# A change to a kernel

A Trainium2 kernel in raw Bass. Each change is traced through the code before it is run; then its result is given, and at the end why.

## The inputs

From the reference program:

~~~python
D_MODEL = 1024
BATCH = 1
SEQ = 512
DEPTH = 2
D_MIX = D_MODEL
CHUNK = 128
A_GROUPS = 4
A_WIDTH = D_MIX // 4
A_HEAD = A_WIDTH // A_GROUPS
B_GROUPS = 4
B_WIDTH = D_MIX // 4
CONV_W = 3
C_HEADS = 4
C_WIDTH = D_MIX // 2
C_HEAD = C_WIDTH // C_HEADS
ROPE_BASE = 10000.0
D_PROJ = 2 * A_WIDTH + 3 * B_WIDTH + 4 * C_WIDTH
D_FF = 2816
MACARON = 0.5
EPS = 1e-6
N_EVEN = (DEPTH + 1) // 2
N_ODD = DEPTH // 2
POOL_DIM = D_MODEL // 2
POOL_WINDOWS = (2, 4, 8, 16)
N_POOL_GROUPS = len(POOL_WINDOWS)
POOL_GROUP_DIM = POOL_DIM // N_POOL_GROUPS
MLA_HEADS = 8
QK_NOPE_DIM = 64
QK_ROPE_DIM = 32
QK_DIM = QK_NOPE_DIM + QK_ROPE_DIM
V_HEAD_DIM = 64
Q_LORA_RANK = 256
KV_LORA_RANK = 128
Q_BLOCK = 128
EVEN_IN_DIM = POOL_DIM + Q_LORA_RANK + KV_LORA_RANK + QK_ROPE_DIM
EVEN_MIX_DIM = POOL_DIM + MLA_HEADS * V_HEAD_DIM
LRU_WIDTH = D_MODEL
LRU_HEADS = 4
LRU_HEAD_DIM = LRU_WIDTH // LRU_HEADS
CONV_WIDTH = 4
LRU_C = 8.0
MEM_TOKENS = 256
MEM_HEADS = 4
RMS_EPS = 1e-6
def setup_inputs(seed=0):
    out = dict(first_inputs(seed))
    for name, value in second_inputs(seed + 1).items():
        if name != "x":
            out[name + "_2"] = value
    return out
def setup_inputs(seed=0):
    import zlib
    import numpy as np
    out = dict(_drawn_inputs(seed))
    spreads = {}
    factors = {'ev_norm_2': 4.138,
     'ev_pool_scale_2': 4.693,
     'ev_q_norm_2': 8.0,
     'ev_kv_norm_2': 8.0,
     'od_norm_2': 4.72,
     'od_b_rgate_2': 8.0,
     'od_b_igate_2': 8.0,
     'xa_norm_x_2': 8.0,
     'xa_norm_mem_2': 8.0,
     'ffn_norm_2': 3.138,
     'final_norm_2': 2.792}
    for name, (base, spread) in spreads.items():
        noise = np.random.default_rng([zlib.crc32(name.encode()), seed]).standard_normal(out[name].shape)
        drawn = base * np.exp(spread * noise) if base else spread * noise
        out[name] = __import__('jax').numpy.asarray(drawn.astype(out[name].dtype))
    for name, factor in factors.items():
        out[name] = (out[name] * factor).astype(out[name].dtype)
    return out
~~~

## The kernel

This version passes the check below. Parts that the changes do not touch are left out, as marked.

~~~python
from contextlib import ExitStack
import numpy as np
import concourse.bass as bass
from concourse import mybir
F32 = mybir.dt.float32
F32R = mybir.dt.float32r
I32 = mybir.dt.int32
ALU = mybir.AluOpType
ACT = mybir.ActivationFunctionType
AX = mybir.AxisListType
P = 128
SEQ = 512
D = 1024
KD = D // P
NB = SEQ // P
# ... lines 16 to 18 left out
EPS = 1e-6
UNIT = KD * P
SLOTS = 4
AHEAD = 2
MEM = 256
# ... lines 24 to 28 left out
NOPE = 64
ROPE = 32
QK = NOPE + ROPE
XH = 4
LRU_HEADS = 4
LRU_C = 8.0
F_STAGE = (0, 2, 3, 5, 8, 11)
# ... lines 36 to 40 left out
def column_plan():
    layer = {}
    at = 0
# ... lines 44 to 49 left out
    at = 0
    for name, n in (("first", 8), ("final1", 8), ("qn", 2), ("kvn", 1), ("pool", 4), ("od", 8),
                    ("cw", 32), ("cb", 8), ("br", 8), ("bi", 8), ("lam", 8), ("xax", 16), ("xam", 16),
                    ("ffn", 16), ("final2", 8), ("freq", 1), ("sign", 1)):
# ... lines 54 to 58 left out
def unit_order():
# ... lines 60 to 67 left out
    def memory(a):
        for h in range(XH):
            out.extend((kind, a, h, j) for kind in ("xq", "xk", "xv") for j in range(2))
        out.extend(("xo", a, m) for m in range(KD))
# ... lines 72 to 91 left out
SHARED = {
# ... lines 93 to 108 left out
    "start_vector": "zero blocks gains",
}
SEMAPHORE = {event: name for name, events in SHARED.items() for event in events.split()}
class Signals:
# ... lines 113 to 119 left out
    def tick(self, name, *event, by=1):
        of = SEMAPHORE.get(name, name)
        self.counts[of] = self.counts.get(of, 0) + by
        self.values[(name, *event)] = self.counts[of]
        return self.handle(of), by
    def at(self, name, *event):
        return self.handle(SEMAPHORE.get(name, name)), self.known[(name, *event)] if self.known else 1
class Memory:
    def __init__(self, nc, ctx):
# ... lines 129 to 132 left out
        self.gxh, self.gxl = sb("gxh", KD * SEQ, F32R), sb("gxl", KD * SEQ, F32R)
        self.raw = [sb(f"raw{r}", UNIT) for r in range(SLOTS)]
        self.whi = [sb(f"whi{r}", UNIT, F32R) for r in range(SLOTS)]
        self.wlo = [sb(f"wlo{r}", UNIT, F32R) for r in range(SLOTS)]
        self.R, self.acc = sb("R", SEQ), sb("acc", SEQ)
        self.sq, self.xs, self.sd = sb("sq", SEQ), sb("xs", SEQ), sb("sd", SEQ)
        self.ones, self.ident = sb("ones", P), sb("ident", P)
        self.lcols = [sb(f"lcol{l}", LCOL["all"]) for l in range(DEPTH)]
        self.rcol = sb("rcol", RCOL["all"])
# ... lines 142 to 147 stand in the diff
        self.m3 = self.mixer3_tiles()
    def sb(self, name, cols, dt=F32):
        return self.stack.enter_context(self.nc.sbuf_tensor(name, [P, cols], dt))
    def group(self, prefix, table):
        out = {}
        for name, cols, dt in table:
# ... lines 154 to 205 left out
    def rc(self, name, j=0, n=1):
        return self.rcol[:, RCOL[name] + j:RCOL[name] + j + n]
    def lc(self, l, name, j=0, n=1):
        return self.lcols[l][:, LCOL[name] + j:LCOL[name] + j + n]
def seq(t, k, n=SEQ):
    return t[:, k * n:(k + 1) * n]
def gain_after(M, i):
    if i == -1:
        return lambda m: M.rc("first", m)
    for l in range(DEPTH):
        if i == F_STAGE[2 * l]:
# ... lines 217 to 219 left out
        if i == F_STAGE[2 * l + 1]:
            return lambda m: M.lc(l, "next", m)
    name, at = {6: ("xax", 0), 7: ("ffn", 0), 8: ("od", 0), 9: ("xax", 8), 10: ("ffn", 8), 11: ("final2", 0)}[i]
    return lambda m: M.rc(name, at + m)
LENS = [SEQ - P * i for i in range(NB)]
OFFS = [sum(LENS[:i]) for i in range(NB)]
# ... lines 226 to 229 left out
def tensor_program(pe, S, M):
    bank = M.bank
    holds = {}
    ring = [0]
    def claim(b, *emptied):
        if b in holds:
            pe.wait_ge(*S.at(*holds[b]))
        holds[b] = emptied
        return bank[b]
    def next_bank(*emptied):
        ring[0] += 1
        return claim((ring[0] - 1) % 4, *emptied)
    def unit(key, out, pairs, first=True, last=True, arrive=None):
# ... lines 243 to 251 left out
        for k, (h, l) in enumerate(pairs):
            mm = pe.matmul(out, seq(lo, k, P), h, start=False, stop=last and k == len(pairs) - 1)
        mm.then_inc(*S.tick("used", u))
    gx = [(seq(M.gxh, k), seq(M.gxl, k)) for k in range(KD)]
# ... lines 256 to 261 left out
        return pe.matmul(out, lo[:, cols], h, start=False, stop=last)
    def open_unit(key):
        u = U[key]
        pe.wait_ge(*S.at("hi", u))
        pe.wait_ge(*S.at("lo", u))
        return u
    def total(emptied, of, n=SEQ):
# ... lines 269 to 276 stand in the diff
        per = len(keys) // KD
        for m in range(KD):
            b = next_bank("xs", i, m)
# ... lines 280 to 299 stand in the diff
        i, T = M1_STAGE[l], M.m1[l]
        for j in range(4):
            project(("m1", l, j), next_bank("ga", l, j)[:, :], i if j == 0 else None)
            if j == 0:
                norm(i)
                pe.wait_ge(*S.at("blocks"))
            if j == 2:
                for n in range(2):
                    b = claim(4 + n, "csq", l, n)
                    pe.wait_ge(*S.at("gelu", l, n))
                    pe.matmul(b[:, :], M.blocks[:, :], seq(T["vg"], n), start=True, stop=True).then_inc(
                        *S.tick("mean", l, n))
        for n in range(2):
            b = claim(4 + n, "vroot", l, n)
            pe.wait_ge(*S.at("csq", l, n))
            pe.matmul(b[:, :], M.blocks[:, :], seq(T["vtg"], n), start=True, stop=True).then_inc(*S.tick("var", l, n))
        def head_variance(h):
            b = claim(4, "hroot", l, h)
            pe.wait_ge(*S.at("rsq", l, h))
            pe.matmul(b[:, :], M.ones[:, :], T["rsq"][:, :], start=True, stop=True).then_inc(*S.tick("hvar", l, h))
        for h in range(C_HEADS):
# ... lines 321 to 325 left out
            b4 = claim(4, "vtok", l, h)
            pe.wait_ge(*S.at("vT", l, h))
            pe.wait_ge(*S.at("centring", l))
            for n in range(NB):
                mm = pe.matmul(seq(b4, n, P), seq(T["vT"], n, P), T["centring"][:, :], start=True, stop=True)
            mm.then_inc(*S.tick("vturn", l, h))
# ... lines 332 to 334 left out
            for n, (b, o) in enumerate(((5, 0), (6, 0), (7, 0), (7, 256))):
                if n < 3:
                    claim(b, "sm", l, h, min(n, 2) if n < 2 else 3)
                mm = pe.matmul(bank[b][:, o:o + LENS[n]], seq(T["kr"], n, P), T["qr"][:, n * P:SEQ], start=True, stop=True)
                if n != 2:
                    mm.then_inc(*S.tick("score1", l, h, n))
            b4 = claim(4, "ret", l, h)
            for n in range(NB):
                pe.wait_ge(*S.at("sm", l, h, n))
                mm = pe.matmul(b4[:, n * P:SEQ], seq(T["vtok"], n, P), T["sm"][:, OFFS[n]:OFFS[n] + LENS[n]],
                               start=n == 0, stop=n == NB - 1)
            mm.then_inc(*S.tick("inner", l, h))
        head_variance(C_HEADS - 1)
        for j in range(2):
            b = claim(6 + j, "vtg", l, j)
            pe.wait_ge(*S.at("vn", l, j))
            for n in range(NB):
                tr = pe.transpose(seq(b, n, P), T["vg"][:, j * SEQ + n * P:j * SEQ + (n + 1) * P], M.ident[:, :])
            tr.then_inc(*S.tick("gturn", l, j))
        pe.wait_ge(*S.at("ws", l))
        for j in range(2):
            b = claim(4 + j, "gbias", l, j)
            pe.wait_ge(*S.at("vtg", l, j))
            for k in range(2):
                for n in range(NB):
                    c = j * SEQ + n * P + k * 64
                    mm = pe.matmul(b[k * 64:k * 64 + 64, n * P:(n + 1) * P], T["vtg"][:, c:c + 64],
                                   seq(T["ws"], 2 * j + k, P), start=True, stop=True)
            mm.then_inc(*S.tick("gmix", l, j))
# ... lines 364 to 369 left out
    def mixer2():
        T = M.m2
        project(("m2", 0), next_bank("c", 2)[:, :], M2_STAGE)
        norm(M2_STAGE)
# ... lines 374 to 376 left out
        project(("m2", 4), claim(4, "ub", 0)[:, :])
        pe.wait_ge(*S.at("total", 2))
        total(("Rn", 0), seq(T["K"], 0)).then_inc(*S.tick("fsum"))
        project(("m2", 5), claim(5, "ub", 1)[:, :])
        project(("m2", 6), claim(6, "ub", 2)[:, :])
# ... lines 382 to 392 left out
        for n in range(NB):
# ... lines 394 to 398 left out
            mm = pe.matmul(b[:, :], T["cl2"][:, ts], M.whi[u % SLOTS][:, wide], start=False, stop=True)
            mm.then_inc(*S.tick("kv_up", MLA_HEADS + n) if n < NB - 1 else S.tick("used", u))
        u = open_unit(("poolw",))
        for j in range(4):
            b = next_bank("pool_lo", j)
            pe.wait_ge(*S.at("pooled", j))
            mm = product3(b[:, :], u, slice(j * P, (j + 1) * P), seq(T["yh"], j), seq(T["yl"], j), True, True)
        mm.then_inc(*S.tick("used", u))
        for j in (0, 1):
            pe.wait_ge(*S.at("latent", j))
        for half in range(2):
            u = open_unit(("qup", half))
            for e in range(4):
                b = next_bank(*(("rot_a", half), ("rot_b", half), ("qnope", half, 1), ("qnope", half, 3))[e])
                for k in range(2):
                    mm = product3(b[:, :], u, slice((2 * e + k) * P, (2 * e + k + 1) * P), T[f"ch{k}"][:, :],
                                  T[f"cl{k}"][:, :], k == 0, k == 1)
                mm.then_inc(*S.tick("q_up", half, e) if e < 3 else S.tick("used", u))
        b = claim(7, "off")
        pe.transpose(b[:, 0:P], M.causal[:, :], M.ident[:, :]).then_inc(*S.tick("turned_mask"))
# ... lines 419 to 436 left out
        def values(h):
# ... lines 438 to 440 left out
            for j in range(NB):
                pe.wait_ge(*S.at("pt2", h, j))
                mm = pe.matmul(b[0:64, j * P:SEQ], seq(T[f"Vs{n}"], j, NOPE),
                               T[f"pt{n}"][:, COL_AT[j]:COL_AT[j] + SEQ - j * P], start=j == 0, stop=j == NB - 1)
            mm.then_inc(*S.tick("pv2", h))
# ... lines 446 to 455 left out
    def memory(a):
        i, T = XA_STAGE[a], M.xa[a]
        norm(i)
        mp = [(seq(T["mh"], k, MEM), seq(T["ml"], k, MEM)) for k in range(KD)]
        def head_tiles(h):
# ... lines 461 to 465 left out
            if h % 2 == 0:
                pe.wait_ge(*S.at("macc", a))
                total(("mroot", a, h), M.acc[:, 0:MEM], MEM).then_inc(*S.tick("msum", a, h))
# ... lines 469 to 472 left out
            b = claim(6, "Vh", a, h)
            for j in range(2):
                pe.wait_ge(*S.at("VT", a, h, j))
            for s in range(2):
                for j in range(2):
                    tr = pe.transpose(seq(b, 2 * s + j, P), T["VT"][:, j * MEM + s * P:j * MEM + (s + 1) * P],
                                      M.ident[:, :])
            tr.then_inc(*S.tick("xvturn", a, h))
        def scores(h):
# ... lines 482 to 484 left out
            for n in range(NB):
                b = claim(4 + n // 2, "exp3", a, h, n + 1) if n % 2 == 0 else b
                for j in range(2):
                    mm = pe.matmul(seq(b, n % 2, MEM), T["Qh"][:, j * SEQ + n * P:j * SEQ + (n + 1) * P],
                                   seq(T["Kh"], j, MEM), start=j == 0, stop=j == 1)
                if n % 2:
                    mm.then_inc(*S.tick("score3", a, h, n // 2))
        def values(h):
            for n in range(NB):
                pe.wait_ge(*S.at("pn3", a, h, n))
            for s in range(2):
                b = claim(6 + s, "pt3", a, h, s)
                for n in range(NB):
                    tr = pe.transpose(seq(b, n, P), T[f"pr{h % 2}"][:, n * MEM + s * P:n * MEM + (s + 1) * P],
                                      M.ident[:, :])
                tr.then_inc(*S.tick("turn3", a, h, s))
            for j in range(2):
# ... lines 502 to 505 left out
                for s in range(2):
                    mm = pe.matmul(b[:, :], T[f"Vh{h % 2}"][:, s * MEM + j * P:s * MEM + (j + 1) * P], seq(T["pt"], s),
                                   start=s == 0, stop=s == 1)
                mm.then_inc(*S.tick("pv3", a, h, j))
# ... lines 510 to 516 left out
        residual(i, [("xo", a, m) for m in range(KD)], [(seq(T["yh"], k), seq(T["yl"], k)) for k in ALL_Y],
                 [("y3", a, k) for k in ALL_Y])
    def mixer3():
        T = M.m3
        def gate_products(h):
# ... lines 522 to 524 left out
            for o in range(4):
                b = claim(4 + o, "sig", h, o)
                for k in range(2):
                    mm = product3(b[:, :], u, slice((2 * o + k) * P, (2 * o + k + 1) * P), seq(T[f"xh{n}"], k),
                                  seq(T[f"xl{n}"], k), k == 0, k == 1)
            mm.then_inc(*S.tick("used", u))
        norm(M3_STAGE)
        for h in (0, 2):
            for e in range(2):
                for j in range(2):
                    project(("m3x", h + e, j), next_bank("xp", h + e, j)[:, :],
                            M3_STAGE if (h, e, j) == (0, 0, 0) else None)
            for e in range(2):
                gate_products(h + e)
                for j in range(2):
# ... lines 540 to 546 stand in the diff
        ffn(2 * l)
        mixer1(l)
        ffn(2 * l + 1)
    mixer2()
    memory(0)
    ffn(4)
# ... lines 553 to 559 stand in the diff
        if u >= NU:
            return
        r = u % SLOTS
        act.wait_ge(*S.at(f"loaded{r}", u))
        if u >= SLOTS:
            act.wait_ge(*S.at("used", u - SLOTS))
        act.activation(M.whi[r][:, :], M.raw[r][:, :], ACT.Copy).then_inc(*S.tick("hi", u))
    def ahead(key):
# ... lines 568 to 574 stand in the diff
        for m in range(KD):
            for j in range(per):
                ahead(keys[m * per + j])
            act.wait_ge(*S.at("xs", i, m))
            act.wait_ge(*S.at("acc", i, m - 1))
            act.activation(M.sq[:, :], M.xs[:, :], ACT.Square).then_inc(*S.tick("sq", i, m))
    def fresh():
        act.wait_ge(*S.at("rcol"))
        for m in range(KD):
# ... lines 584 to 592 stand in the diff
            ahead(("gate", f, m))
            if m == 0:
                root(i)
            ahead(("up", f, m))
            act.wait_ge(*S.at("a", f, m))
            if m:
# ... lines 599 to 601 left out
    def mixer1(l):
        i, T = M1_STAGE[l], M.m1[l]
        act.wait_ge(*S.at("gx", i - 1, KD - 1))
        for t, src in ((T["ct"], T_in["cos"]), (T["sn"], T_in["sin"]), (T["dk"], T_in["decay"]),
                       (T["ws"], T_in["ws"][l]), (T["bs"], T_in["bs"][l])):
            act.dma_start(t[:, :], src).then_inc(*S.tick("tables", l, by=16))
        for j in range(4):
            ahead(("m1", l, j))
            if j == 0:
                root(i)
# ... lines 612 to 614 left out
            if j == 2:
                for n in range(2):
                    act.wait_ge(*S.at("centred", l, n))
                    act.activation(seq(T["vtg"], n), seq(T["vg"], n), ACT.Square).then_inc(*S.tick("csq", l, n))
        for n in range(2):
            act.wait_ge(*S.at("var", l, n))
            act.activation((T["kr"], T["qr"])[n][:, :], bank[4 + n][:, :], ACT.Sqrt, bias=EPS, scale=1.0 / 64).then_inc(
                *S.tick("vroot", l, n))
        def head_root(h):
# ... lines 624 to 626 left out
            act.activation(T["inv"][:, :], bank[4][:, :], ACT.Sqrt, bias=EPS, scale=1.0 / P).then_inc(
                *S.tick("hroot", l, h))
        for h in range(C_HEADS):
# ... lines 630 to 637 left out
            act.activation(T["vtok"][:, :], bank[4][:, :], ACT.Copy).then_inc(*S.tick("vtok", l, h))
# ... lines 639 to 646 left out
            act.activation(T["rsq"][:, :], T["ret"][:, :], ACT.Square).then_inc(*S.tick("rsq", l, h))
        head_root(C_HEADS - 1)
        for j in range(2):
            act.wait_ge(*S.at("gturn", l, j))
            act.activation(seq(T["vtg"], j), bank[6 + j][:, :], ACT.Copy).then_inc(*S.tick("vtg", l, j))
# ... lines 652 to 654 left out
    def mixer2():
        T = M.m2
        act.wait_ge(*S.at("gx", M2_STAGE - 1, KD - 1))
        act.dma_start(T["pos"][:, :], T_in["pos"]).then_inc(*S.tick("pos2", by=16))
        act.dma_start(T["inv"][:, :], T_in["invcnt"]).then_inc(*S.tick("pos2", by=16))
# ... lines 660 to 663 left out
        root(M2_STAGE)
        ahead(("m2", 1))
        ahead(("m2", 2))
        for j in range(KD):
            act.activation(seq(T["K"], j), seq(M.x, j), ACT.Square, scale=M.rc("final1", j)).then_inc(*S.tick("fsq", j))
# ... lines 669 to 671 left out
        act.activation(M.sq[:, :], M.sq[:, :], ACT.Sqrt, bias=EPS, scale=1.0 / D).then_inc(*S.tick("Rn_root"))
# ... lines 673 to 675 left out
        act.activation(T["ub0"][:, 0:SEQ], seq(T["Q"], 6), ACT.Square).then_inc(*S.tick("csq2", 2))
# ... lines 677 to 682 left out
        for j in range(2):
            act.wait_ge(*S.at("c", j))
            act.activation(T[f"ub{1 + j}"][:, 0:SEQ], seq(T["Q"], 4 + j), ACT.Square).then_inc(*S.tick("csq2", j))
        act.wait_ge(*S.at("kvsum"))
        act.wait_ge(*S.at("rstd", M2_STAGE))
        act.activation(M.sd[:, :], bank[7][:, :], ACT.Sqrt, bias=EPS, scale=1.0 / P).then_inc(*S.tick("kvroot"))
        act.wait_ge(*S.at("qsum"))
        act.wait_ge(*S.at("kv_rstd"))
        act.activation(M.sd[:, :], bank[7][:, :], ACT.Sqrt, bias=EPS, scale=0.5 / P).then_inc(*S.tick("qroot"))
# ... lines 692 to 699 left out
        for h in range(MLA_HEADS):
            act.wait_ge(*S.at("kv_up", h))
            act.activation(T["K"][0:64, h * SEQ:(h + 1) * SEQ], bank[h_bank(h)][0:64, :], ACT.Copy).then_inc(
                *S.tick("knope", h))
        for n in range(NB):
            act.wait_ge(*S.at("kv_up", MLA_HEADS + n) if n < NB - 1 else S.at("used", U[("kvup",)]))
            act.activation(seq(T["V"], n), bank[4 + n % 2][:, :], ACT.Copy).then_inc(*S.tick("V", n))
        ahead(("poolw",))
        act.wait_ge(*S.at("used", U[("poolw",)]))
        for j in range(4):
            act.activation(seq(T["yh"], j), bank[p_bank(j)][:, :], ACT.Copy, scale=M.rc("pool", j)).then_inc(
# ... lines 711 to 728 left out
        scale = QK ** -0.5
        def exponentials(h):
# ... lines 731 to 734 left out
            for i in range(NB):
                act.activation(T[f"pr{n}"][:, ROW_AT[i]:ROW_AT[i] + WIDE[i]], bank[i][:, 0:WIDE[i]], ACT.Exp,
                               bias=T[f"mx{n}"][:, i:i + 1], scale=scale, accum_out=T[f"sums{n}"][:, i:i + 1]).then_inc(
# ... lines 738 to 752 left out
    def memory(a):
# ... lines 754 to 756 left out
        act.dma_start(T["mem"][:, :].rearrange("p (k t) -> p k t", k=KD),
                      T_in["memT"].rearrange("(k p) t -> p k t", p=P)).then_inc(*S.tick("mem", a, by=16))
        scale = (D // XH) ** -0.5
        def head_tiles(h):
            for j in range(2):
                ahead(("xq", a, h, j))
            if h % 2 == 0:
                act.wait_ge(*S.at("msum", a, h))
                act.wait_ge(*S.at("m_rstd", a, h - 2) if h else S.at("rstd", i))
                act.activation(M.sd[:, 0:MEM], bank[7][:, 0:MEM], ACT.Sqrt, bias=EPS, scale=1.0 / D).then_inc(
# ... lines 767 to 773 left out
            act.activation(T[f"Vh{h % 2}"][:, :], bank[6][:, :], ACT.Copy).then_inc(*S.tick("Vh", a, h))
        def exponentials(h):
# ... lines 776 to 778 left out
            for s in range(2):
                act.wait_ge(*S.at("mx3", a, h, s))
                for e in range(2):
                    m = 2 * s + e
                    act.activation(seq(T[f"pr{n}"], m, MEM), seq(bank[4 + s], e, MEM), ACT.Exp,
                                   bias=T[f"mx{n}"][:, m:m + 1], scale=scale,
                                   accum_out=T[f"sums{n}"][:, m:m + 1]).then_inc(*S.tick("exp3", a, h, m))
        def turned(h):
            if h:
                act.wait_ge(*S.at("pv3", a, h - 1, 1))
            for s in range(2):
                act.wait_ge(*S.at("turn3", a, h, s))
                act.activation(seq(T["pt"], s), bank[6 + s][:, :], ACT.Copy).then_inc(*S.tick("pt3", a, h, s))
# ... lines 792 to 798 left out
        residual(i, [("xo", a, m) for m in range(KD)])
    def mixer3():
        T = M.m3
        root(M3_STAGE)
        act.wait_ge(*S.at("gx", M3_STAGE - 1, KD - 1))
        act.dma_start(T["pos"][:, :], T_in["pos"]).then_inc(*S.tick("pos3", by=16))
        act.wait_ge(*S.at("lam", "ready"))
        act.activation(T["lt"][:, 0:8], T["lt"][:, 0:8], ACT.Exp, scale=-1.0).then_inc(*S.tick("lam_exp"))
# ... lines 807 to 811 left out
        def recurrence(h):
# ... lines 813 to 817 left out
            for j in range(2):
                act.activation(seq(T["rr"], j), bank[4 + j][:, :], ACT.Sigmoid,
                               bias=T["hc"][:, 2 * n + j:2 * n + j + 1]).then_inc(*S.tick("sig", h, j))
            for j in range(2):
                act.activation(seq(T["ii"], j), bank[6 + j][:, :], ACT.Sigmoid,
                               bias=T["hc"][:, 4 + 2 * n + j:5 + 2 * n + j]).then_inc(*S.tick("sig", h, 2 + j))
# ... lines 824 to 828 left out
            for j in range(2):
                act.activation(seq(T["aa"], j), seq(T["rr"], j), ACT.Exp, scale=-1.0).then_inc(*S.tick("decayed", h, j))
            for j in range(2):
                act.wait_ge(*S.at("decayed", h, j))
                act.activation(seq(T["rr"], j), seq(T["aa"], j), ACT.Square).then_inc(*S.tick("a2", h, j))
            for j in range(2):
                act.wait_ge(*S.at("w", h, j))
                act.activation(seq(T["uu"], j), seq(T["uu"], j), ACT.Sqrt).then_inc(*S.tick("mult", h, j))
# ... lines 837 to 854 left out
            ahead(("m3w", h + 1))
            ahead(("m3g", h + 1, 0))
            ahead(("m3g", h + 1, 1))
            recurrence(h + 1)
        residual(M3_STAGE, [("o3", m) for m in range(KD)])
    for m in range(0, KD, 2):
# ... lines 861 to 868 stand in the diff
        mixer1(l)
        ffn(2 * l + 1)
    mixer2()
    memory(0)
    ffn(4)
# ... lines 874 to 884 stand in the diff
    def next(self):
        self.n += 1
        return (self.n - 1) % 4
    def many(self, n):
        return [self.next() for _ in range(n)]
def bank_plan():
# ... lines 891 to 894 left out
    def residual(i):
        for m in range(KD):
            out["xs", i, m] = ring.next()
    for l in range(DEPTH):
        ffn(2 * l)
        residual(F_STAGE[2 * l])
# ... lines 901 to 908 left out
        residual(F_STAGE[2 * l + 1])
# ... lines 910 to 920 left out
    for a in range(2):
        if a:
            ffn(4)
            residual(F_STAGE[4])
# ... lines 925 to 938 left out
    residual(F_STAGE[5])
# ... lines 940 to 947 left out
def vector_program(dve, S, M):
    bank = M.bank
    def at_bank(*key):
        return bank[BANK[key]]
    def rstd(i):
        dve.wait_ge(*S.at("root", i))
        dve.reciprocal(M.R[:, :], M.sd[:, :]).then_inc(*S.tick("rstd", i))
    def used(*key):
        return S.at("used", U[key])
    def residual(i, last, scale):
        gain = gain_after(M, i)
        dve.wait_ge(*S.at("sum", i))
        dve.memset(M.acc[:, :], 0.0).then_inc(*S.tick("acc", i, -1))
        for m in range(KD):
            dve.wait_ge(*used(*last(m)))
            dve.wait_ge(*S.at("acc", i, m - 1))
            if i == M2_STAGE:
                dve.wait_ge(*S.at("x_scaled", m))
            elif i:
                dve.wait_ge(*S.at("x", i - 1, m))
            else:
                dve.wait_ge(*S.at(f"x_tile{m}"))
# ... lines 970 to 977 stand in the diff
            dve.wait_ge(*S.at("sq", i, m))
            dve.tensor_tensor(M.acc[:, :], M.acc[:, :], M.sq[:, :], ALU.add).then_inc(*S.tick("acc", i, m))
    def fresh():
        dve.wait_ge(*S.at("rcol"))
        for m in range(KD):
# ... lines 983 to 988 stand in the diff
            if m == 0:
                rstd(i)
                dve.wait_ge(*S.at("rstd", i))
            dve.wait_ge(*used("gate", f, m))
            if m:
                dve.wait_ge(*S.at("silu", f, m - 1))
            dve.tensor_tensor(T["a"][:, :], at_bank("a", f, m)[:, :], M.R[:, :], ALU.mult).then_inc(*S.tick("a", f, m))
# ... lines 996 to 998 left out
            dve.tensor_tensor(T["u"][:, :], at_bank("u", f, m)[:, :], M.R[:, :], ALU.mult).then_inc(*S.tick("u", f, m))
# ... lines 1000 to 1008 left out
    def mixer1(l):
# ... lines 1010 to 1015 left out
        dve.wait_ge(*S.at("fill", "ones"))
        dve.wait_ge(*S.at("masks", "ident"))
        dve.wait_ge(*S.at("masks", "causal"))
        dve.scalar_tensor_tensor(T["centring"][:, :], M.ones[:, :], -1.0 / P, M.ident[:, :], ALU.mult, ALU.add).then_inc(
            *S.tick("centring", l))
        dve.memset(T["z"][:, 0:2], 0.0).then_inc(*S.tick("z0", l))
        for j in range(4):
            if j == 0:
                rstd(i)
                dve.wait_ge(*S.at("rstd", i))
# ... lines 1026 to 1028 left out
            dve.tensor_tensor(T["ga"][:, :], at_bank("ga", l, j)[:, :], M.R[:, :], ALU.mult).then_inc(*S.tick("ga", l, j))
# ... lines 1030 to 1034 left out
            if j == 1:
                dve.tensor_tensor(T["ct"][:, :], T["ct"][:, :], M.R[:, :], ALU.mult).then_inc(*S.tick("rot_table", l))
                dve.tensor_tensor(T["sn"][:, :], T["sn"][:, :], M.R[:, :], ALU.mult).then_inc(*S.tick("rot_table", l))
            if j == 2:
                for n in range(2):
                    dve.wait_ge(*S.at("mean", l, n))
                    dve.scalar_tensor_tensor(seq(T["vg"], n), bank[4 + n][:, :], -1.0 / 64, seq(T["vg"], n), ALU.mult,
                                             ALU.add).then_inc(*S.tick("centred", l, n))
        for n in range(2):
            t = (T["kr"], T["qr"])[n]
            dve.wait_ge(*S.at("vroot", l, n))
            dve.reciprocal(t[:, :], t[:, :]).then_inc(*S.tick("vinv", l, n))
# ... lines 1047 to 1050 left out
        def finish_head(h):
            tile = 4 + h
            dve.wait_ge(*S.at("hroot", l, h))
            dve.reciprocal(T["inv"][:, :], T["inv"][:, :]).then_inc(*S.tick("hinv", l, h))
# ... lines 1055 to 1060 left out
        def rotate(h, e, out):
# ... lines 1062 to 1072 left out
            dve.tensor_tensor(out[:, :], out[:, :], T["t1"][:, :], ALU.add).then_inc(*S.tick("rope", l, h, e))
        dve.wait_ge(*S.at("rot_table", l))
        for h in range(C_HEADS):
# ... lines 1076 to 1078 left out
            dve.tensor_tensor(T["vT"][:, :], at_bank("vT", l, h)[:, :], M.R[:, :], ALU.mult).then_inc(*S.tick("vT", l, h))
# ... lines 1080 to 1088 left out
            dve.tensor_tensor(T["ga"][:, :], at_bank("gg", l, h)[:, :], M.R[:, :], ALU.mult).then_inc(*S.tick("gg", l, h))
# ... lines 1090 to 1100 left out
            dve.tensor_scalar(T["ret"][:, :], bank[4][:, :], 1.0, None, ALU.mult).then_inc(*S.tick("ret", l, h))
        for j in range(2):
            dve.wait_ge(*S.at("gmix", l, j))
            bias = seq(T["bs"], j, P)[:, None, :].to_broadcast([P, NB, P])
# ... lines 1105 to 1107 left out
            dve.tensor_tensor(T["ga"][:, :].rearrange("p (n t) -> p n t", n=NB),
                              bank[4 + j][:, :].rearrange("p (n t) -> p n t", n=NB), bias, ALU.add).then_inc(
# ... lines 1110 to 1116 left out
        for j in range(2):
# ... lines 1118 to 1121 left out
            dve.tensor_tensor(cg[:, :], at_bank("cg", l, j)[:, :], M.R[:, :], ALU.mult).then_inc(*S.tick("cg", l, j))
            dve.wait_ge(*S.at("cg", l, j))
            dve.tensor_tensor(cg[:, :], cg[:, :], M.R[:, :], ALU.mult).then_inc(*S.tick("cg2", l, j))
# ... lines 1125 to 1129 left out
            for n in (1, 2):
                dve.wait_ge(*S.at("cv", l, j, n - 1))
                dve.scalar_tensor_tensor(cg[:, :], z[:, n:n + SEQ], M.lc(l, "conv", 2 * n + j), cg[:, :], ALU.mult,
                                         ALU.add).then_inc(*S.tick("cv", l, j, n))
            dve.wait_ge(*S.at("cv", l, j, 2))
            dve.tensor_tensor(cg[:, :], cg[:, :], M.R[:, :], ALU.mult).then_inc(*S.tick("cvR", l, j))
# ... lines 1136 to 1141 left out
    def mixer2():
# ... lines 1143 to 1152 left out
        dve.tensor_scalar(angle, angle, M.rc("freq"), None, ALU.mult).then_inc(*S.tick("angle", 1))
        dve.wait_ge(*S.at("angle", 1))
        dve.tensor_scalar(whole, angle, 1.0 / TWO_PI, 12582912.0, ALU.mult, ALU.add).then_inc(*S.tick("angle", 2))
        dve.wait_ge(*S.at("angle", 2))
        dve.tensor_scalar(whole, whole, -12582912.0, None, ALU.add).then_inc(*S.tick("angle", 3))
        for n, part in enumerate((p1, p2, p3)):
            dve.wait_ge(*S.at("angle", 3 + n))
            dve.scalar_tensor_tensor(angle, whole, -part, angle, ALU.mult, ALU.add).then_inc(*S.tick("angle", 4 + n))
# ... lines 1161 to 1272 left out
        yf, scale = tmp, QK ** -0.5
# ... lines 1274 to 1340 left out
    def memory(a):
        i, T = XA_STAGE[a], M.xa[a]
        scale = (D // XH) ** -0.5
# ... lines 1344 to 1349 left out
        sq = T["pr0"]
# ... lines 1351 to 1387 left out
        def soften(h):
# ... lines 1389 to 1398 left out
            dve.reciprocal(T[f"sums{n}"][:, :], T[f"sums{n}"][:, :]).then_inc(*S.tick("recip3", a, h))
# ... lines 1400 to 1425 left out
    def mixer3():
# ... lines 1427 to 1435 left out
        dve.tensor_scalar(w, e, 2.0, None, ALU.add).then_inc(*S.tick("lam", 2))
        dve.wait_ge(*S.at("lam", 2))
        dve.reciprocal(w, w).then_inc(*S.tick("lam", 3))
# ... lines 1439 to 1444 left out
        for n in (15, 13, 11, 9, 7, 5, 3):
            dve.wait_ge(*S.at("series", n + 2, 1))
            dve.tensor_scalar(hc[:, :], hc[:, :], 1.0 / n, None, ALU.add).then_inc(*S.tick("series", n, 0))
# ... lines 1448 to 1450 left out
        dve.tensor_scalar(hc[:, :], hc[:, :], 1.0, None, ALU.add).then_inc(*S.tick("lam", 6))
# ... lines 1452 to 1454 left out
        dve.scalar_tensor_tensor(sp8[:, :], w, 2.0, sp8[:, :], ALU.mult, ALU.add).then_inc(*S.tick("lam", 8))
# ... lines 1456 to 1463 left out
        def x_tile(h, j):
            xp, c = T[f"xp{j}"], seq(T[f"xc{h % 2}"], j)
            dve.wait_ge(*used("m3x", h, j))
            dve.wait_ge(*S.at("rstd", M3_STAGE))
            dve.tensor_tensor(xp[:, 4:], at_bank("xp", h, j)[:, :], M.R[:, :], ALU.mult).then_inc(*S.tick("xp", h, j))
# ... lines 1469 to 1472 left out
            dve.tensor_scalar(c, xp[:, 1:1 + SEQ], col("cw", 0), col("cb", 0), ALU.mult, ALU.add).then_inc(
                *S.tick("cv3_first", h, j))
            dve.wait_ge(*S.at("cv3_first", h, j))
            for k in range(3):
                if k:
                    dve.wait_ge(*S.at("cv3", h, j, k - 1))
                dve.scalar_tensor_tensor(c, xp[:, 2 + k:2 + k + SEQ], col("cw", 8 * (k + 1)), c, ALU.mult,
                                         ALU.add).then_inc(*S.tick("cv3", h, j, k))
# ... lines 1481 to 1485 left out
        def recurrence(h):
            n = h % 2
            for j in range(2):
# ... lines 1489 to 1491 left out
                dve.scalar_tensor_tensor(seq(T["rr"], j), seq(T["rr"], j), sp8[:, h * 2 + j:h * 2 + j + 1], cut[:, :],
                                         ALU.mult, ALU.add).then_inc(*S.tick("la", h, j))
# ... lines 1494 to 1497 left out
            for j in range(2):
                dve.wait_ge(*S.at("a2", h, j))
                dve.scalar_tensor_tensor(seq(T["uu"], j), seq(T["rr"], j), 1.0, seq(T["uu"], j), ALU.add,
# ... lines 1501 to 1504 left out
            for j in range(2):
# ... lines 1506 to 1508 left out
                dve.tensor_tensor(seq(T["ga"], j), at_bank("m3ga", h, j)[:, :], M.R[:, :], ALU.mult).then_inc(
# ... lines 1510 to 1515 left out
            for j in range(2):
                dve.wait_ge(*S.at("drive", h, j))
                dve.wait_ge(*S.at("decayed", h, j))
                dve.tensor_tensor_scan(seq(T["t"], j), seq(T["aa"], j), seq(T["uu"], j), 0.0, ALU.mult,
                                       ALU.add).then_inc(*S.tick("scan", h, j))
# ... lines 1521 to 1533 left out
        for h in (0, 2):
            if h:
                dve.wait_ge(*S.at("sig", h - 1, 3))
            for n, name in enumerate(("br", "bi")):
                dve.wait_ge(*S.at("lam", 7))
                dve.tensor_scalar(hc[:, 4 * n:4 * n + 4], M.rc(name, 2 * h, 4), 1.0, None, ALU.mult).then_inc(
# ... lines 1540 to 1551 left out
    dve.memset(M.sd[:, 0:64], 0.0).then_inc(*S.tick("zero"))
    dve.wait_ge(*S.at("zero"))
    dve.wait_ge(*S.at("fill", "blocks"))
    dve.tensor_copy(M.blocks[0:64, 64:P], M.sd[0:64, 0:64]).then_inc(*S.tick("blocks"))
    dve.tensor_copy(M.blocks[64:P, 0:64], M.sd[64:P, 0:64]).then_inc(*S.tick("blocks"))
    fresh()
# ... lines 1558 to 1563 left out
        ffn(2 * l)
        mixer1(l)
        ffn(2 * l + 1)
    mixer2()
    memory(0)
    ffn(4)
# ... lines 1570 to 1581 stand in the diff
    pool.memset(M.ident[:, :], 0.0).then_inc(*S.tick("fill", "ident"))
    pool.wait_ge(*S.at("fill", "ident"))
    pool.affine_select(out=M.ident[:, :], in_=M.ident[:, :], compare_op=ALU.not_equal, fill=1.0, base=0,
                       pattern=[[-1, P]], channel_multiplier=1).then_inc(*S.tick("masks", "ident"))
    pool.affine_select(out=M.causal[:, :], in_=M.causal[:, :], compare_op=ALU.is_ge, fill=0.0, base=0,
                       pattern=[[1, P]], channel_multiplier=-1).then_inc(*S.tick("masks", "causal"))
# ... lines 1588 to 1592 left out
def sync_program(sp, S, M, T_in):
    sp.dma_start(M.rcol[:, :], T_in["rcols"]).then_inc(*S.tick("rcol", by=16))
    for m in range(1, KD, 2):
        sp.dma_start(seq(M.x, m), T_in["xT"][m * P:(m + 1) * P, :]).then_inc(*S.tick(f"x_tile{m}", by=16))
    for u in range(NU):
        r = u % SLOTS
# ... lines 1599 to 1604 stand in the diff
        sync_program(nc.sync, S, M, T_in)
        pool_program(nc.gpsimd, S, M)
        tensor_program(nc.tensor, S, M)
        scalar_program(nc.scalar, S, M, T_in)
        vector_program(nc.vector, S, M)
        return S.values
# ... lines 1611 to 1617 left out
def stream(i):
# ... lines 1619 to 1622 left out
    for l in range(DEPTH):
# ... lines 1624 to 1630 left out
        wo = i["w_out"][l].reshape(KD, P, D)[list(Y_ORDER)].reshape(D, D)
# ... lines 1632 to 1636 left out
    kr = np.concatenate([np.zeros((D, 64), np.float32), kr, swap], 1)
# ... lines 1638 to 1685 left out
def kernel(**inputs):
# ... lines 1687 to 1690 left out
    lcols = np.stack([np.concatenate([columns(v) for v in (
        i["ffn1_norm"][l], i["mix_norm"][l], i["ffn2_norm"][l],
        *((i["ffn1_norm"][l + 1], np.ones(D, np.float32)) if l + 1 < DEPTH else (i["final_norm"], i["ev_norm_2"][0])),
# ... lines 1694 to 1708 left out
    def program(known):
        nc = bacc.Bacc("TRN2", target_bir_lowering=False, num_devices=1)
        T_in = {k: nc.dram_tensor(k, a.shape, mybir.dt.from_np(a.dtype), kind="ExternalInput").ap()
                for k, a in arrays.items()}
        T_in["outT"] = nc.dram_tensor("outT", (D, SEQ), F32, kind="ExternalOutput").ap()
# ... lines 1714 to 1718 left out
~~~

## The check

Each version is built for the chip and then run in the instruction-level simulator with its race detector on. The run must end, and the outputs must be finite and agree with the reference within bounds. A version can fail by a data race, a semaphore race, a deadlock, NaN or inf, wrong values, a read of memory that it has not written, or a refusal by the build. The simulator fills memory that was never written with NaN and refuses most reads of bytes that still belong to an earlier tile.

## Change 1, to the kernel above

~~~diff
--- before.py
+++ after.py
@@ -142,6 +142,7 @@
         self.blocks, self.causal = sb("blocks", P), sb("causal", P)
         self.bank = [ctx.enter_context(nc.psum_tensor(f"bank{n}", [P, 512], F32)) for n in range(8)]
         self.f = [self.ffn_tiles(f) for f in range(6)]
+        self.squares = [self.sq, self.xs, self.sd, self.acc, self.R, self.f[0]["a"], self.f[0]["s"], self.f[0]["u"]]
         self.m1 = [self.mixer1_tiles(l) for l in range(DEPTH)]
         self.m2 = self.mixer2_tiles()
         self.xa = [self.memory_tiles(a) for a in range(2)]
@@ -269,8 +270,6 @@
         b = claim(7, *emptied)
         return pe.matmul(b[:, 0:n], M.ones[:, :], of, start=True, stop=True)
     def norm(i):
-        if i == 0:
-            return
         pe.wait_ge(*S.at("acc", i - 1, KD - 1))
         total(("root", i), M.acc[:, :]).then_inc(*S.tick("sum", i))
     def residual(i, keys, pairs, arrive):
@@ -280,20 +279,26 @@
             for j in range(per):
                 part = slice(j * KD, min((j + 1) * KD, len(pairs)))
                 unit(keys[m * per + j], b[:, :], pairs[part], j == 0, j == per - 1, arrive[part] if m == 0 else None)
-    def fresh():
-        pe.wait_ge(*S.at("fill", "ones"))
-        b = claim(7, "root", 0)
-        for m in range(KD):
-            pe.wait_ge(*S.at("sq", -1, m))
-            mm = pe.matmul(b[:, :], M.ones[:, :], (M.sq, M.xs)[m % 2][:, :], start=m == 0, stop=m == KD - 1)
-            mm.then_inc(*S.tick("fresh_sum", m) if m < KD - 1 else S.tick("sum", 0))
+    def last_norm():
+        b = claim(7, "root", 12)
+        pe.wait_ge(*S.at("acc", 11, KD - 2))
+        pe.wait_ge(*S.at("sq", 11, KD - 1))
+        for n in range(NB):
+            pe.matmul(b[:, n:n + 1], seq(M.acc, n, P), M.ones[:, 0:1], start=True, stop=False)
+            mm = pe.matmul(b[:, n:n + 1], seq(M.sq, n, P), M.ones[:, 0:1], start=False, stop=True)
+        mm.then_inc(*S.tick("sum", 12))
+        b = claim(6, "xo")
+        pe.wait_ge(*S.at("spread"))
+        pe.matmul(b[:, :], M.ones[:, :], M.R[:, :], start=True, stop=True).then_inc(*S.tick("last_rstd"))
     def ffn(f):
         i, T = F_STAGE[f], M.f[f]
         for m in range(KF):
             project(("gate", f, m), next_bank("a", f, m)[:, :], i if m == 0 else None)
-            if m == 0:
+            if m == 0 and f:
                 norm(i)
             project(("up", f, m), next_bank("u", f, m)[:, :])
+            if m == 0 and not f:
+                norm(i)
         residual(i, [("down", f, m, j) for m in range(KD) for j in range(3)],
                  [(seq(T["hh"], k), seq(T["hl"], k)) for k in range(KF)], [("hidden", f, k) for k in range(KF)])
     def mixer1(l):
@@ -540,7 +545,7 @@
                     project(("m3g", h + e, j), next_bank("m3ga", h + e, j)[:, :])
         residual(M3_STAGE, [("o3", m) for m in range(KD)], [(seq(T["yh"], k), seq(T["yl"], k)) for k in ALL_Y],
                  [("y4", k) for k in ALL_Y])
-    fresh()
+    pe.wait_ge(*S.at("fill", "ones"))
     pe.wait_ge(*S.at("masks", "ident"))
     pe.wait_ge(*S.at("masks", "causal"))
     for l in range(DEPTH):
@@ -553,7 +558,7 @@
     mixer3()
     memory(1)
     ffn(5)
-    norm(12)
+    last_norm()
 def scalar_program(act, S, M, T_in):
     bank = M.bank
     def split_hi(u):
@@ -568,7 +573,7 @@
         split_hi(U[key] + AHEAD)
     def root(i):
         act.wait_ge(*S.at("sum", i))
-        act.wait_ge(*(S.at("rstd", i - 1) if i else S.at("blocks")))
+        act.wait_ge(*(S.at("rstd", i - 1) if i else S.at("acc", -1, KD - 1)))
         act.activation(M.sd[:, :], bank[7][:, :], ACT.Sqrt, bias=EPS, scale=1.0 / D).then_inc(*S.tick("root", i))
     def residual(i, keys):
         per = len(keys) // KD
@@ -584,9 +589,13 @@
             act.wait_ge(*S.at(f"x_tile{m}"))
             act.activation(seq(M.gxh, m), seq(M.x, m), ACT.Copy, scale=M.rc("first", m)).then_inc(
                 *S.tick("gxh_act", m))
-            if m > 1:
-                act.wait_ge(*S.at("fresh_sum", m - 2))
-            act.activation((M.sq, M.xs)[m % 2][:, :], seq(M.x, m), ACT.Square).then_inc(*S.tick("sq", -1, m))
+            if m == KD // 2:
+                split_hi(0)
+        split_hi(1)
+        for m in range(KD):
+            if m == 0:
+                act.wait_ge(*S.at("blocks"))
+            act.activation(M.squares[m][:, :], seq(M.x, m), ACT.Square).then_inc(*S.tick("sq", -1, m))
     def ffn(f):
         i, T = F_STAGE[f], M.f[f]
         for m in range(KF):
@@ -861,8 +870,6 @@
         act.dma_start(seq(M.x, m), T_in["xT"][m * P:(m + 1) * P, :]).then_inc(*S.tick(f"x_tile{m}", by=16))
     for l in range(DEPTH):
         act.dma_start(M.lcols[l][:, :], T_in["lcols"][l]).then_inc(*S.tick("lcols", by=16))
-    for u in range(AHEAD):
-        split_hi(u)
     fresh()
     for l in range(DEPTH):
         ffn(2 * l)
@@ -874,11 +881,13 @@
     mixer3()
     memory(1)
     ffn(5)
-    root(12)
-    act.wait_ge(*S.at("xo"))
-    act.dma_start(T_in["outT"].rearrange("(k p) t -> p k t", p=P),
-                  M.x[:, :].rearrange("p (k t) -> p k t", k=KD)).then_inc(*S.tick("out", by=16))
-    act.wait_ge(*S.at("out"))
+    act.wait_ge(*S.at("sum", 12))
+    act.wait_ge(*S.at("rstd", 11))
+    act.activation(M.sd[:, 0:NB], bank[7][:, 0:NB], ACT.Sqrt, bias=EPS, scale=1.0 / D).then_inc(*S.tick("root", 12))
+    for m in range(0, KD, 2):
+        act.wait_ge(*S.at("xo", m))
+        act.dma_start(T_in["outT"][m * P:(m + 1) * P, :], seq(M.x, m)).then_inc(*S.tick("out_act", by=16))
+    act.wait_ge(*S.at("out_act"))
 class Ring:
     def __init__(self):
         self.n = 0
@@ -970,8 +979,14 @@
             dve.scalar_tensor_tensor(M.xs[:, :], at_bank("xs", i, m)[:, :], scale, seq(M.x, m), ALU.mult,
                                      ALU.add).then_inc(*S.tick("xs", i, m))
             dve.wait_ge(*S.at("xs", i, m))
-            dve.tensor_scalar(seq(M.gxh, m), M.xs[:, :], gain(m), None, ALU.mult).then_inc(*S.tick("gxh", i, m))
+            if i < F_STAGE[5]:
+                dve.tensor_scalar(seq(M.gxh, m), M.xs[:, :], gain(m), None, ALU.mult).then_inc(*S.tick("gxh", i, m))
             dve.tensor_scalar(seq(M.x, m), M.xs[:, :], 1.0, None, ALU.mult).then_inc(*S.tick("x", i, m))
+            if i == F_STAGE[5]:
+                if m < KD - 1:
+                    dve.wait_ge(*S.at("sq", i, m))
+                    dve.tensor_tensor(M.acc[:, :], M.acc[:, :], M.sq[:, :], ALU.add).then_inc(*S.tick("acc", i, m))
+                continue
             dve.wait_ge(*S.at("gxh", i, m))
             dve.scalar_tensor_tensor(seq(M.gxl, m), M.xs[:, :], gain(m), seq(M.gxh, m).bitcast(F32), ALU.mult,
                                      ALU.subtract).then_inc(*S.tick("gx", i, m))
@@ -983,6 +998,12 @@
             dve.wait_ge(*S.at("gxh_act", m))
             dve.scalar_tensor_tensor(seq(M.gxl, m), seq(M.x, m), M.rc("first", m), seq(M.gxh, m).bitcast(F32), ALU.mult,
                                      ALU.subtract).then_inc(*S.tick("gx", -1, m))
+        for m in range(1, KD):
+            dve.wait_ge(*S.at("sq", -1, m))
+            if m > 1:
+                dve.wait_ge(*S.at("acc", -1, m - 1))
+            dve.tensor_tensor(M.acc[:, :], (M.acc if m > 1 else M.squares[0])[:, :], M.squares[m][:, :],
+                              ALU.add).then_inc(*S.tick("acc", -1, m))
     def ffn(f):
         i, T = F_STAGE[f], M.f[f]
         for m in range(KF):
@@ -1570,12 +1591,17 @@
     mixer3()
     memory(1)
     ffn(5)
-    rstd(12)
+    dve.wait_ge(*S.at("root", 12))
+    dve.reciprocal(M.sd[:, NB:2 * NB], M.sd[:, 0:NB]).then_inc(*S.tick("rstd", 12))
     dve.wait_ge(*S.at("rstd", 12))
+    dve.wait_ge(*S.at("x", 11, KD - 1))
+    for n in range(NB):
+        dve.tensor_scalar(seq(M.R, n, P), M.ident[:, :], M.sd[:, NB + n:NB + n + 1], None, ALU.mult).then_inc(
+            *S.tick("spread"))
+    dve.wait_ge(*S.at("last_rstd"))
     for m in range(KD):
-        dve.wait_ge(*S.at("x", 11, m))
-        dve.scalar_tensor_tensor(seq(M.x, m), seq(M.x, m), M.rc("final2", m), M.R[:, :], ALU.mult, ALU.mult).then_inc(
-            *S.tick("xo"))
+        dve.scalar_tensor_tensor(seq(M.x, m), seq(M.x, m), M.rc("final2", m), bank[6][:, :], ALU.mult,
+                                 ALU.mult).then_inc(*S.tick("xo", m))
 def pool_program(pool, S, M):
     for name, t in (("ones", M.ones), ("blocks", M.blocks), ("causal", M.causal)):
         pool.memset(t[:, :], 1.0).then_inc(*S.tick("fill", name))
@@ -1599,6 +1625,10 @@
         if u >= SLOTS:
             sp.wait_ge(*S.at("lo", u - SLOTS))
         sp.dma_start(M.raw[r][:, :], T_in["stream"][u]).then_inc(*S.tick(f"loaded{r}", u, by=16))
+    for m in range(1, KD, 2):
+        sp.wait_ge(*S.at("xo", m))
+        sp.dma_start(T_in["outT"][m * P:(m + 1) * P, :], seq(M.x, m)).then_inc(*S.tick("out_sp", by=16))
+    sp.wait_ge(*S.at("out_sp"))
 def build(nc, T_in, known):
     with ExitStack() as ctx:
         S, M = Signals(nc, ctx, known), Memory(nc, ctx)
~~~

### Trace

**Step 1, the hunks.**
- Memory: new list `M.squares` names eight existing tiles; no allocation.
- PE: `norm(0)` now runs like other norms; `fresh()` goes; `last_norm()` uses banks 7 and 6 and events `sum 12`, `spread`, `last_rstd`. In `ffn(0)` the norm moves behind the "up" projection.
- PE start: a wait on `fill ones` replaces `fresh()`.
- ACT: `root(0)` waits on `acc -1 7` instead of `blocks`; `fresh()` calls `split_hi(0)` and `split_hi(1)` and writes squares into `M.squares[m]`; the old prefetch loop goes.
- ACT tail: a root over 4 columns, and output DMAs for even tiles.
- DVE residual: stage 11 drops `gxh` and `gxl` and skips the last `acc` add.
- DVE `fresh()`: a running sum into `M.acc`.
- DVE tail: reciprocal of 4 columns, spread through `M.ident` into `M.R`, final product from bank 6.
- SP: output DMAs for odd tiles.

**Step 2, the list by index.** `[self.sq, self.xs, self.sd, self.acc, self.R, self.f[0]["a"], self.f[0]["s"], self.f[0]["u"]]` gives 0 = sq, 1 = xs, 2 = sd, 3 = acc, 4 = R, 5 = a, 6 = s, 7 = u. The ACT loop writes x_m squared to entry m. Is `M.sd` still in use when entry 2 is written? DVE zeroes `M.sd[:, 0:64]` and copies from it twice into `M.blocks`, each copy ticking `blocks`. ACT waits for the recorded `blocks` value before m = 0, which is the second tick since `values` keeps the last. That closes entry 2. Entry 3 is `M.acc`, which is also the accumulator of the DVE loop, so the two loops need running side by side.

**Step 3, the DVE sum by hand.** The loop waits on `("sq", -1, m)`, and for m > 1 on `("acc", -1, m - 1)`, then writes `M.acc[:, :]`.
- m = 1: waits for square 1. Reads entry 0 (sq) and entry 1 (xs), writes `M.acc`.
- m = 2: waits for square 2. Reads `M.acc` and `M.sd`, writes `M.acc`.
- m = 3: waits for square 3. Reads `M.acc` as in0 and `M.squares[3]`, which is `M.acc` again, as in1.
- m = 7: adds `u`, and ticks `acc -1 7`.

On ACT, square 3 writes `M.acc` as well: `act.activation(M.squares[m][:, :], ...)` with m = 3.

**Step 4, is ACT's write of `M.acc` ordered against DVE's m = 1 and m = 2 writes?** ACT has one wait in that loop, `if m == 0: act.wait_ge(*S.at("blocks"))`. Between squares 1 and 3 it waits for nothing from DVE, so ACT's square 3 does not follow DVE's m = 1. In the other direction, DVE's m = 1 needs only square 1 and m = 2 only square 2. Neither needs square 3, so DVE does not follow it either. The earlier DVE loop over `gxl` waits on `gxh_act m`, whose ticks all precede every square on ACT; it gives no order after any square. The engines have separate instruction streams that meet only through semaphores, as the Trainium skill's architecture page states. Two writes of the same 512 columns on 128 partitions, and DVE's m = 2 read, are therefore unordered with ACT's write. This is a data race that no printed line closes.

**Step 5, what values result.** If ACT's square 3 lands before DVE's m = 1 write, x3 squared is lost and m = 3 doubles x0²+x1²+x2². If it lands after m = 2, x0²+x1²+x2² is lost and m = 3 doubles x3². If it lands between the two adds, x0²+x1² is lost and m = 3 doubles x3²+x2². All orders without tearing are finite and wrong: no order gives the sum of eight squares. `M.R` of stage 0 is then wrong for the first FFN. Wrong values are thus a second consequence, but they appear only in the output comparison.

**Step 6, the other shared entries.** Entry 4 (`M.R`) is read by DVE at m = 4; its next writer is `rstd(0)`, later on DVE, behind `root 0`, which waits on `acc -1 7`. Entry 2 is rewritten by ACT's `root(0)`, also behind `acc -1 7`. Entries 5 to 7 are f[0] tiles rewritten in `ffn(0)`: `a` and `u` by DVE itself after rstd, which needs `root 0` and hence `acc -1 7`; the writer of `s` stands in left-out lines. `M.acc` is reset by `memset` in `residual(0)` only after `sum 0`. These close, leaving entry 3 alone.

**Step 7, does the new start order deadlock?** PE runs gate 0, up 0, then `norm(0)`. These need units 0 and 1; ACT's `fresh()` splits both. ACT then runs `ahead(gate)`, which splits unit 2, and `root(0)`, which waits on `sum 0`. PE reaches it without any further hi unit. Up takes the next ring bank, unheld so early. DVE waits at `rstd(0)` for `root 0`. The chain acc, sum, root, rstd has no cycle. The lines producing `lo` are left out.

**Step 8, the tail.** `last_norm` waits on `acc 11 6`, ticked by DVE for m < 7, and on `sq 11 7`. The matmuls use `M.acc` blocks as stationary and `M.ones[:, 0:1]` as moving, giving 128 token sums in one column. Four columns share bank 7. Each `start=True` clears the bits of the whole bank but not the data, as the Trainium skill's PSUM page says, and each two-matmul group finishes before the next starts, so finished columns survive. ACT's root reads 4 columns after `sum 12`. DVE writes `M.sd[:, 4:8]`, waits on `rstd 12`, and spreads into `M.R`; ones times that diagonal gives 1/rms per token on every partition. The product reads bank 6 after `last_rstd`. Only one tensor operand is in PSUM, which the engine allows.

**Step 9, outputs and removed events.** Even tiles leave through ACT behind `xo m`, odd ones through SP behind `xo m`, and each queue waits for its own semaphore at the end. `gx 11` and `gxh 11` have no printed waiter left. `fresh_sum` loses its ticks and waits together.

**Step 10, weighing.** The tail and the start order hold by the printed lines. The fault is entry 3 of `M.squares`: the accumulator doubles as a scratch square. The unordered ACT write against DVE's m = 1 and m = 2 accesses exists on every schedule and is met at the start of the run, before any output exists to be compared. Wrong values would follow in every order but come later. The forecast is a data race on `M.acc`.

Verdict before the run: it fails with a data race (chance of passing: 2 in 100).

### Result

The version failed with a data race.

~~~text
RaceCondition: Single-core race (core 0)
WRITE(acc) without proper synchronization with prior op WRITE(acc) which is Activation instruction #20, but this WRITE is only synchronized with Activation instructions through #18.
Prior Instruction I-19322 : ACT Activation out=[dt.float32@acc_set:[[512, 128], [1, 512]]] in=[dt.float32@x_set+1536:[[4096, 128], [1, 512]], 0, 1, 0] func=ActivationFunctionType.Square  update:S[sq]++1
Current Instruction I-22449 : DVE TensorTensor wait:S[sq]>=2 out=[dt.float32@acc_set:[[512, 128], [1, 512]]] in=[dt.float32@sq_set:[[512, 128], [1, 512]], dt.float32@xs_set:[[512, 128], [1, 512]]] op=AluOpType.add  update:S[acc]++1
~~~

## Trying a fix

Step 4 found this. The message's WRITE(acc) by Activation #20 is ACT's square 3 into `M.squares[3]`; DVE's m = 1 add waits only for `S[sq]>=2`, hence its order through #18. The accumulator must hold square 0, the one square complete before any DVE write.

~~~diff
--- before.py
+++ after.py
@@ -143,5 +143,5 @@
         self.bank = [ctx.enter_context(nc.psum_tensor(f"bank{n}", [P, 512], F32)) for n in range(8)]
         self.f = [self.ffn_tiles(f) for f in range(6)]
-        self.squares = [self.sq, self.xs, self.sd, self.acc, self.R, self.f[0]["a"], self.f[0]["s"], self.f[0]["u"]]
+        self.squares = [self.acc, self.sq, self.xs, self.sd, self.R, self.f[0]["a"], self.f[0]["s"], self.f[0]["u"]]
         self.m1 = [self.mixer1_tiles(l) for l in range(DEPTH)]
         self.m2 = self.mixer2_tiles()
~~~

ACT writes `M.acc` only as square 0, and DVE's m = 1 add waits for square 1, so the write is closed and every later add meets a separate tile. `M.sd`, now entry 3, stays behind the `blocks` wait. No space or count changes. What remains is a fault that the early stop hid, in the tail or behind left-out lines; the printed waits there close, so a pass is likely. Chance of passing: 88 in 100.

The patched version passed the check.

The run confirms that moving `self.acc` to the front closes the race and that no second fault was hidden behind it in the simulator; the patched version was not run on a chip. It cures the fault, adds no wait and gives up no part of the change. The cause's "must hold square 0" and "the one square" are too narrow: `("sq", -1, m)` at m = 1 covers squares 0 and 1, so index 1 would be ordered too.

## Why change 1 failed

The deciding rule comes from the message and from the architecture page of the Trainium skill: engines run in parallel and are ordered only through semaphores.

The earlier `fresh()` alternated `M.sq` and `M.xs`, with `fresh_sum` waits guarding their reuse, and summed on PE; `acc` had no part in it.

The values on a chip would be wrong too (not run): the add at m = 3 takes `M.acc` twice, so no order yields the sum of eight squares.

The trace in hindsight. The forecast was right. Steps 2 to 4 decided it, and they hold: index 3 is `M.acc`, and ACT's write of it is not ordered against DVE's accesses at m = 1 and m = 2. Step 5's three orders recompute as stated. The writer of `s` in step 6 and the producers of `lo` in step 7 rested on left-out lines. The patched version keeps the tail and the start order, so the deadlock question of step 7 and the bank 7 and bank 6 reasoning of step 8 are borne out, for the simulator only.

To carry over. When a change lends existing tiles as scratch to one engine while another engine accumulates, look for the accumulator itself in the list, and check that its scratch write is ordered before the first accumulating write and that the add making that write reads it. With order alone the race would go, but the first accumulating write would still overwrite the square.
